# Modulated RWKV-7 mixing block followed by a gated convolutional feed-forward layer

A Trainium2 kernel in Tile, and a series of changes to it. Each change is traced through the code, then its result is given.

Weights stream through `unit` as 128×128 tiles, are split into high and low halves by ScalarE and VectorE, and each product is three matmuls in `mm3`. Every `mm3` ends with `tick()`, which advances the generators in `sides`, so that the recurrence (`stage1`, `inverse`, `transfer`, `chain`, `norm`) is traced between the projection matmuls. PSUM is eight tags `b0` to `b7` with one slot each, shared by projections and recurrence; the scratch tiles of `c2` have one or two slots. Data order comes from generated semaphores, while the order in which tiles of a tag get their slots is the order of the traced first writes. The sets `taken`, `bonused`, `grammed` and `normed` hold back a trace until the readers of an earlier tile have been traced.

## The kernel

This version passes the check below.

~~~python
from contextlib import ExitStack
import numpy as np
import concourse.bacc as bacc
import concourse.bass as bass
import concourse.tile as tile
from concourse import mybir
from concourse.bass_utils import run_bass_kernel_spmd
F32 = mybir.dt.float32
F32R = mybir.dt.float32r
AF = mybir.ActivationFunctionType
ALU = mybir.AluOpType
T = 512
P = 128
HD = 64
NC = T // HD
CH = 8
KAPPA = float(np.exp(-0.5))
RMS_EPS = 1e-6
GN_EPS = 64e-5
VEC_D = ["b0", "b1", "b2", "b3", "b4", "b5", "t0", "t1", "t2", "t3", "t4", "t5", "npre", "npost", "fpre", "fpost",
         "mu0", "mu1", "mu2", "mu3", "mu4", "mu5", "w0", "a0", "kk", "ka", "rk", "lnw", "lnb", "c"]
VI = {n: i for i, n in enumerate(VEC_D)}
class Cfg:
    def __init__(self, D, F, LW, LA, LG):
        self.D, self.F, self.LW, self.LA, self.LG = D, F, LW, LA, LG
        self.KT = D // P
        self.FT = F // P
        self.GT = LG // P
        self.units = plan(self)
        self.nchunks = -(-len(self.units) // CH)
def out_passes(kt):
    sizes = []
    while kt:
        s = 8 if kt >= 10 else (6 if kt >= 8 else min(kt, 2))
        sizes.append(s)
        kt -= s
    return sizes
def plan(g):
    KT, FT, GT = g.KT, g.FT, g.GT
    u = []
    nv0 = min(3, KT - 2) if KT > 2 else 0
    for kt in range(KT):
        u += [("w1", kt, 0), ("a1", kt, 0)] + [("g1", kt, j) for j in range(GT)]
        u += [("v", kt, b) for b in range(nv0)]
    for b in range(nv0, KT - 2):
        u += [("v", kt, b) for kt in range(KT)]
    u += [("v", kt, b) for kt in range(KT) for b in (KT - 2, KT - 1)]
    for b in range(KT - 2):
        u += [("k", kt, b) for kt in range(KT // 2)] + [("w2", 0, b), ("a2", 0, b)]
        u += [("k", kt, b) for kt in range(KT // 2, KT)]
    u += [(n, 0, KT - 2) for n in ("w2", "a2")]
    u += [("k", kt, b) for kt in range(KT) for b in (KT - 2, KT - 1)]
    u += [(n, 0, KT - 1) for n in ("w2", "a2")]
    for b in range(KT):
        u += [("r", kt, b) for kt in range(KT)]
        if b:
            u += [("g2", j, b - 1) for j in range(GT)]
    u += [("g2", j, KT - 1) for j in range(GT)]
    w0 = min(6, KT // 2)
    u += [("wo", kt, b) for b in (0, 1) for kt in range(w0)]
    u += [("wo", kt, b) for kt in range(w0, KT) for b in (0, 1)]
    for b in range(2, KT):
        u += [("wo", kt, b) for kt in range(KT)]
    nf = min(2, FT)
    u += [("fi", kt, q * FT + j) for kt in range(KT) for j in range(nf) for q in (0, 1)]
    for j in range(nf, FT):
        u += [("fi", kt, q * FT + j) for q in (0, 1) for kt in range(KT)]
    b0 = 0
    for n in out_passes(KT):
        u += [("fo", f, b) for f in range(FT) for b in range(b0, b0 + n)]
        b0 += n
    return u
def consts():
    i = np.arange(P)
    col = {}
    parts = []
    def add(name, a):
        col[name] = (sum(p.shape[1] for p in parts), a.shape[1])
        parts.append(a.astype(np.float32))
    h, m = i // HD, i % HD
    j = np.arange(HD)
    add("id64", (m[:, None] == j[None]).astype(np.float32))
    add("bo", (h[:, None] == h[None]).astype(np.float32))
    add("bo64", (h[:, None] == h[None]) / 64.0)
    add("cen", np.eye(P) - (h[:, None] == h[None]) / 64.0)
    strict = (j[None] < m[:, None]).astype(np.float32)
    add("m1", np.concatenate([strict, np.ones((P, HD)), strict], 1))
    incl = (m[:, None] <= j[None]).astype(np.float32)
    one = np.ones((P, HD), np.float32)
    hA = (h == 0)[:, None]
    add("m2", np.concatenate([np.where(hA, one, incl), np.where(hA, incl, one)], 1))
    add("mq0", np.concatenate([np.where(hA, one, incl), one], 1))
    add("mq1", np.concatenate([one, np.where(hA, incl, one)], 1))
    sc = np.ones((P, T), np.float32)
    sc[:, ::HD] = 0
    add("scan", sc)
    add("sel", (i % 32 == 0).astype(np.float32)[:, None])
    return np.concatenate(parts, 1), col
CONST, CCOL = consts()
def body(ctx, tc, g, ap):
    nc = tc.nc
    KT, FT, GT, D = g.KT, g.FT, g.GT, g.D
    V, S, G, PE = nc.vector, nc.scalar, nc.gpsimd, nc.tensor
    PSUM, DRAM = bass.MemoryType.PSUM, bass.MemoryType.DRAM
    cp = ctx.enter_context(tc.tile_pool(name="cp", bufs=1))
    wp = ctx.enter_context(tc.tile_pool(name="wp", bufs=1))
    pp = ctx.enter_context(tc.tile_pool(name="pp", bufs=1, space=PSUM))
    dp = ctx.enter_context(tc.tile_pool(name="dp", bufs=1, space=DRAM))
    def bank(i, shape=(P, T)):
        return pp.tile(list(shape), F32, tag=f"b{i}", name=f"bk{i}")
    def dram(name, shape):
        return dp.tile(list(shape), F32, tag=name, name=name)
    vec = cp.tile([P, len(VEC_D), KT], F32, name="vec")
    S.dma_start(vec, ap["vec"])
    fvec = cp.tile([P, 4, 2 * FT], F32, name="fvec")
    S.dma_start(fvec, ap["fvec"])
    ones = cp.tile([P, P], F32, name="ones")
    V.memset(ones, 1.0)
    def vc(name, kt):
        return vec[:, VI[name], kt:kt + 1]
    eps_r = cp.tile([P, 1], F32, name="eps_r")
    V.memset(eps_r, RMS_EPS)
    eps_g = cp.tile([P, 1], F32, name="eps_g")
    V.memset(eps_g, GN_EPS)
    bt = cp.tile([P, 6, KT], F32, name="bt")
    V.tensor_tensor(bt, vec[:, 0:6, :], vec[:, 6:12, :], ALU.add)
    oka = cp.tile([P, KT], F32, name="oka")
    V.tensor_scalar(oka, vec[:, VI["ka"], :], -1.0, 1.0, ALU.mult, ALU.add)
    csig = cp.tile([P, KT], F32, name="csig")
    S.activation(csig, vec[:, VI["c"], :], AF.Sigmoid)
    cs = cp.tile([P, KT], F32, name="cs")
    V.tensor_tensor(cs, csig, vec[:, VI["c"], :], ALU.mult)
    shm = cp.tile([P, KT], F32, name="shm")
    sm = cp.tile([P, KT], F32, name="sm")
    mods = {q: cp.tile([P, KT], F32, name=f"mod{q}") for q in (2, 3, 4, 5)}
    wst = {"load": 0, "split": 0, "use": 0, "raw": {}, "half": {}}
    def w_load():
        c = wst["load"]
        if c >= g.nchunks:
            return
        r = wp.tile([P, CH * P], F32, tag="wr", name="wr", bufs=3)
        nc.sync.dma_start(r, ap["w"][c])
        wst["raw"][c] = r
        wst["load"] = c + 1
    def w_split():
        h = wst["split"]
        c, o = h // 2, (h % 2) * (CH // 2) * P
        if c >= g.nchunks:
            return
        n = CH // 2 * P
        r = wst["raw"][c][:, o:o + n]
        hi = wp.tile([P, n], F32R, tag="wh", name="wh", bufs=4)
        lo = wp.tile([P, n], F32R, tag="wl", name="wl", bufs=4)
        S.copy(hi, r)
        V.tensor_tensor(lo, r, hi.bitcast(F32), ALU.subtract)
        wst["half"][h] = (hi, lo)
        wst["split"] = h + 1
    def unit(*key):
        i = wst["use"]
        assert g.units[i] == key, (i, g.units[i], key)
        h = i // (CH // 2)
        while wst["load"] < min(g.nchunks, h // 2 + 3):
            w_load()
        while wst["split"] <= min(2 * g.nchunks - 1, h + 2):
            w_split()
        hi, lo = wst["half"][h]
        o = (i % (CH // 2)) * P
        wst["use"] = i + 1
        return hi[:, o:o + P], lo[:, o:o + P]
    sides, fast, urgent = [], [], []
    nt = [0]
    def tick():
        nt[0] += 1
        for s in list(sides):
            for _ in range(2 if s in fast and nt[0] % 2 else 1):
                if s in urgent:
                    with tc.high_priority(HURRY):
                        end = next(s, "end")
                else:
                    end = next(s, "end")
                if end == "end":
                    sides.remove(s)
                    break
    def drain(*gens):
        while any(s in sides for s in gens):
            tick()
    def mm3(out, key, x, start, stop, m=P, kp=P):
        wh, wl = unit(*key)
        xh, xl = x
        PE.matmul(out, wh[0:kp, 0:m], xh[0:kp], start=start, stop=False)
        PE.matmul(out, wh[0:kp, 0:m], xl[0:kp], start=False, stop=False)
        PE.matmul(out, wl[0:kp, 0:m], xh[0:kp], start=False, stop=stop)
        tick()
    def split(pool, src, tag, bufs, parts=P, tagl=None):
        hi = pool.tile([P, T], F32R, tag=tag + "h", name=tag + "h", bufs=bufs)
        lo = pool.tile([P, T], F32R, tag=tag + "l", name=tag + "l", bufs=bufs)
        S.copy(hi[0:parts], src)
        V.tensor_tensor(lo[0:parts], src, hi[0:parts].bitcast(F32), ALU.subtract)
        return hi, lo
    def rstd(pool, acc, b, name):
        ps = bank(b)
        PE.matmul(ps, ones, acc, start=True, stop=True)
        return rstd_of(pool, ps, name)
    def rstd_of(pool, ps, name):
        r = pool.tile([P, T], F32, tag=name, name=name)
        S.activation(r, ps, AF.Ln, bias=eps_r, scale=1.0 / D)
        S.activation(r, r, AF.Exp, scale=-0.5)
        return r
    def exps(after, *acts):
        with tc.issue_after(after.ins):
            last = S.preload_act_table_set("natural_log_exp_and_others")
        for a in acts:
            with tc.issue_after(last.ins):
                last = S.activation(*a[0], **a[1])
        return last
    HURRY = 300
    URG = False
    XB = KT + 1
    xp = ctx.enter_context(tc.tile_pool(name="xp", bufs=1))
    early = ExitStack()
    kp_ = early.enter_context(tc.tile_pool(name="kcp", bufs=1))
    cst = kp_.tile([P, CONST.shape[1]], F32, name="cst")
    S.dma_start(cst, ap["cst"])
    def K(name):
        o, n = CCOL[name]
        return cst[:, o:o + n]
    lp = early.enter_context(tc.tile_pool(name="lp", bufs=1))
    d_th, d_al = dram("d_th", (P, T)), dram("d_al", (P, T))
    d_sg = [dram(f"d_sg{j}", (P, T)) for j in range(GT)]
    d_xk = [dram(f"d_xk{i}", (P, T)) for i in range(KT)]
    d_xr = [dram(f"d_xr{i}", (P, T)) for i in range(KT)]
    d_v = [dram(f"d_v{i}", (P, T)) for i in range(KT)]
    d_vt = [dram(f"d_vt{i}", (T, P)) for i in range(KT)]
    d_y = [dram(f"d_y{i}", (P, T)) for i in range(KT)]
    d_x1 = [dram(f"d_x1{i}", (P, T)) for i in range(KT)]
    hp_stack = ExitStack()
    hp = hp_stack.enter_context(tc.tile_pool(name="hp", bufs=1))
    h_t = [hp.tile([P, T + 1], F32, tag=f"h{k}", name=f"h{k}") for k in range(KT)]
    s1 = ExitStack()
    sp = s1.enter_context(tc.tile_pool(name="sp", bufs=1))
    crep = sp.tile([P, KT, 32], F32, name="crep")
    V.tensor_copy(crep, cs.unsqueeze(2).to_broadcast([P, KT, 32]))
    ada_q = {}
    def ada_load(kt):
        if kt < KT:
            hs = []
            hk = -(-KT // 2)
            for q in range(0, KT, hk):
                t = sp.tile([P, hk, 2 * P], F32, tag="ada", name="ada", bufs=3)
                n = min(hk, KT - q)
                nc.sync.dma_start(t[:, 0:n], ap["ada1"][kt, :, q:q + n])
                hs += [t[:, i] for i in range(n)]
            ada_q[kt] = hs
    acc = sp.tile([P, T], F32, name="acc")
    for kt in range(KT):
        nc.sync.dma_start(h_t[kt][:, 1:T + 1], ap["xT"][kt])
    ada_load(0)
    ada_load(1)
    for kt in range(KT):
        xt = h_t[kt][:, 1:T + 1]
        if kt == 0:
            S.activation(acc, xt, AF.Square)
        else:
            sq = sp.tile([P, T], F32, tag="xn", name="sq", bufs=3)
            S.activation(sq, xt, AF.Square)
            V.tensor_tensor(acc, acc, sq, ALU.add)
    rs1 = rstd(sp, acc, 0, "rs1")
    def gemv(kt):
        if kt >= KT:
            return
        ps = bank(7)
        rows = ada_q.pop(kt)
        for q in range(KT):
            j = q % 4
            PE.matmul(ps[32 * j:32 * j + 32, 0:2 * P], crep[:, q], rows[q], start=q < 4, stop=q >= KT - 4)
        ev = sp.tile([P, 2 * P], F32, tag="ev", name="ev", bufs=2)
        n = min(4, KT) * 32
        S.copy(ev[0:n], ps[0:n, 0:2 * P])
        ada_q[("ev", kt)] = (ev, n)
    def gsel(kt):
        if kt >= KT:
            return
        ev, n = ada_q.pop(("ev", kt))
        ps = bank(7)
        for q in range(2):
            PE.matmul(ps[:, q:q + 1], ev[0:n, q * P:(q + 1) * P], K("sel")[0:n], start=True, stop=True)
        V.tensor_tensor(shm[:, kt:kt + 1], ps[:, 0:1], bt[:, 0, kt:kt + 1], ALU.add)
        V.tensor_tensor(sm[:, kt:kt + 1], ps[:, 1:2], bt[:, 1, kt:kt + 1], ALU.add)
        V.tensor_scalar(sm[:, kt:kt + 1], sm[:, kt:kt + 1], 1.0, vc("npre", kt), ALU.add, ALU.mult)
    def hslot():
        return (xp.tile([P, T], F32R, tag="xh", name="xh", bufs=XB), xp.tile([P, T], F32R, tag="xl", name="xl", bufs=XB))
    def split_to(hl, src):
        S.copy(hl[0], src)
        V.tensor_tensor(hl[1], src, hl[0].bitcast(F32), ALU.subtract)
        return hl
    nv0 = min(3, KT - 2) if KT > 2 else 0
    lbank = [bank(0), bank(1)] + [bank(2 + j) for j in range(GT)]
    vbank = [bank(4 + j) for j in range(nv0)]
    xv = [None] * KT
    xxs = {}
    def pre(kt):
        if kt >= KT:
            return
        h = h_t[kt]
        xn = sp.tile([P, T], F32, tag="xn", name="xn", bufs=3)
        G.tensor_tensor(xn, h[:, 1:T + 1], rs1, ALU.mult)
        V.memset(h[:, 0:1], 0.0)
        S.activation(h[:, 1:T + 1], xn, AF.Identity, bias=shm[:, kt:kt + 1], scale=sm[:, kt:kt + 1])
        xxs[kt] = sp.tile([P, T], F32, tag="xx", name="xx", bufs=2)
        G.tensor_tensor(xxs[kt], h[:, 0:T], h[:, 1:T + 1], ALU.subtract)
    gemv(0)
    gsel(0)
    pre(0)
    gemv(1)
    gsel(1)
    for kt in range(KT):
        ada_load(kt + 2)
        h, xx = h_t[kt], xxs.pop(kt)
        pre(kt + 1)
        def mixed(m):
            t = sp.tile([P, T], F32, tag="xm", name="xm", bufs=4)
            V.scalar_tensor_tensor(t, xx, vc(f"mu{m}", kt), h[:, 1:T + 1], ALU.mult, ALU.add)
            return t
        st, en = kt == 0, kt == KT - 1
        gemv(kt + 2)
        xw = split(sp, mixed(3), "t", 2)
        mm3(lbank[0][0:g.LW], ("w1", kt, 0), xw, st, en, m=g.LW)
        xa = split(sp, mixed(4), "t", 2)
        mm3(lbank[1][0:g.LA], ("a1", kt, 0), xa, st, en, m=g.LA)
        xg = split(sp, mixed(5), "t", 2)
        for j in range(GT):
            mm3(lbank[2 + j], ("g1", kt, j), xg, st, en)
        xv[kt] = split_to(hslot(), mixed(2))
        gsel(kt + 2)
        for j in range(nv0):
            mm3(vbank[j], ("v", kt, j), xv[kt], st, en)
    for src, n, fn, dst in [(lbank[0], g.LW, AF.Tanh, d_th), (lbank[1], g.LA, AF.Copy, d_al)] + [
            (lbank[2 + j], P, AF.Sigmoid, d_sg[j]) for j in range(GT)]:
        t = sp.tile([P, T], F32, tag="xm", name="lr", bufs=4)
        S.activation(t[0:n], src[0:n], fn)
        G.dma_start(dst[0:n], t[0:n])
    s1.close()
    def ada_jobs(pool, vis, bk, pace, KS=2):
        QC = min(512, D)
        nb = QC // P
        todo = [(vi, q, k0) for vi in vis for q in range(D // QC) for k0 in range(0, KT, KS)]
        got = {}
        done = []
        def fetch(i):
            if i < len(todo):
                vi, q, k0 = todo[i]
                got[i] = pool.tile([P, KS, QC], F32, tag="js", name="js", bufs=2)
                nc.sync.dma_start(got[i], ap["ada2"][vi - 2, q, :, k0:k0 + KS])
        def finish():
            vi, q, a = done.pop()
            ps = bank(bk)
            for b in range(nb):
                PE.matmul(ps[:, b:b + 1], a[:, b * P:(b + 1) * P], ones[:, 0:1], start=True, stop=True)
            V.tensor_tensor(mods[vi][:, q * nb:(q + 1) * nb], ps[:, 0:nb], bt[:, vi, q * nb:(q + 1) * nb], ALU.add)
        fetch(0)
        fetch(1)
        yield
        t = 0
        for n, (vi, q, k0) in enumerate(todo):
            if k0 == 0:
                a = pool.tile([P, QC], F32, tag="ja", name="ja", bufs=1)
            w = got.pop(n)
            for i in range(KS):
                k = k0 + i
                if k == 0:
                    V.tensor_scalar(a, w[:, i], cs[:, k:k + 1], None, ALU.mult)
                else:
                    V.scalar_tensor_tensor(a, w[:, i], cs[:, k:k + 1], a, ALU.mult, ALU.add)
                if i == KS - 1:
                    fetch(n + 2)
                if k0 >= KT // 2 and done:
                    finish()
                t += 1
                yield
                if t % pace[0] < pace[1]:
                    yield
            if k0 + KS >= KT:
                done.append((vi, q, a))
        for _ in range(6):
            yield
        finish()
    vp_stack = ExitStack()
    vp = vp_stack.enter_context(tc.tile_pool(name="vp", bufs=1))
    def v_out(ps, b):
        vs = vp.tile([P, T], F32, tag="vs", name="vs", bufs=2)
        S.copy(vs, ps)
        G.dma_start(d_v[b], vs)
        yield
        tp = bank(2 + b % 2)
        for q in range(T // P):
            PE.matmul(tp[:, q * P:(q + 1) * P], vs[:, q * P:(q + 1) * P], K("cen"), start=True, stop=True)
        vt = vp.tile([P, T // P, P], F32, tag="vt", name="vt", bufs=2)
        V.tensor_copy(vt, tp.rearrange("p (q c) -> p q c", c=P))
        G.dma_start(d_vt[b].rearrange("(q p) c -> p q c", p=P), vt)
        yield
    def x_rest():
        for kt in range(KT):
            h = h_t[kt]
            xx = vp.tile([P, T], F32, tag="xx", name="xx", bufs=2)
            V.tensor_tensor(xx, h[:, 0:T], h[:, 1:T + 1], ALU.subtract)
            for m, d in ((1, d_xk), (0, d_xr)):
                t = vp.tile([P, T], F32, tag=f"xm{m}", name="xm", bufs=2)
                V.scalar_tensor_tensor(t, xx, vc(f"mu{m}", kt), h[:, 1:T + 1], ALU.mult, ALU.add)
                G.dma_start(d[kt], t)
                yield
    xrest = x_rest()
    sides.append(xrest)
    jobs = ada_jobs(vp, (4,), 7, (4, 1), 1)
    vouts = [v_out(vbank[j], j) for j in range(nv0)]
    for o in vouts:
        next(o)
    sides += vouts
    def kinner(name, b, x, ps):
        for kt in range(KT):
            mm3(ps, (name, kt, b), x[kt], kt == 0, kt == KT - 1)
        return ps
    for b in range(nv0, KT - 2):
        ps = kinner("v", b, xv, bank(b % 2))
        o = v_out(ps, b)
        next(o)
        sides.append(o)
        if xrest not in sides and jobs is not None:
            sides.append(jobs)
            xk_jobs, jobs = jobs, None
    drain(xrest)
    def next_x(dst, x, kt):
        t = lp.tile([P, T], F32, tag="rl", name="rl", bufs=3)
        nc.sync.dma_start(t, dst[kt])
        x[kt] = split_to(hslot(), t)
    def kouter(name, blocks, banks, x, after=None):
        ps = [bank(b) for b in banks]
        for kt in range(KT):
            for i, b in enumerate(blocks):
                mm3(ps[i], (name, kt, b), x[kt], kt == 0, kt == KT - 1)
            if after:
                after(kt)
        return ps
    xk = [None] * KT
    pv = kouter("v", (KT - 2, KT - 1), (0, 1), xv, lambda kt: next_x(d_xk, xk, kt))
    vl = [v_out(pv[i], KT - 2 + i) for i in range(2)]
    for o in vl:
        next(o)
    for o in vl:
        for _ in o:
            pass
    drain(xk_jobs)
    vp_stack.close()
    hp_stack.close()
    lop = early.enter_context(tc.tile_pool(name="lop", bufs=1))
    ip = early.enter_context(tc.tile_pool(name="ip", bufs=1))
    ss_stack = ExitStack()
    pool_of = [ss_stack.enter_context(tc.tile_pool(name="scn1", bufs=1))]
    def c2(tag, bufs=1, shape=(P, NC, HD)):
        return pool_of[0].tile(list(shape), F32, tag=tag, name=tag, bufs=bufs)
    BND = [c2(f"bnd{i}", 1, (P, NC, 3, HD)) for i in range(2)]
    AB = c2("Ab", 1, (P, NC, P))
    V.memset(AB, 0.0)
    for t in BND:
        V.tensor_copy(t[:, :, 1], K("id64").unsqueeze(1).to_broadcast([P, NC, HD]))
    lor = {}
    def lora_load(name, d, n):
        t = lp.tile([P, T], F32, tag="rl", name="rl", bufs=3)
        nc.sync.dma_start(t[0:n], d[0:n])
        lor[name] = split(lop, t[0:n], "lo" + name[-1], 1, n)
    lora_load("w0", d_th, g.LW)
    lora_load("w1", d_al, g.LA)
    d_bnd = [dram(f"d_bnd{i}", (P, NC, 3, HD)) for i in range(KT)]
    d_gs = [dram(f"d_gs{i}", (P, NC, 3 * HD)) for i in range(KT)]
    d_e = [dram(f"d_e{i}", (P, NC, HD)) for i in range(KT)]
    d_kp = [dram(f"d_kp{i}", (P, NC, HD)) for i in range(KT)]
    BP = 4 if KT % 4 == 0 else 2
    NB = KT // BP
    BLK = BP * 32
    d_tn = [dram(f"d_tn{i}", (BP, 2, 2, NC, 32, 32)) for i in range(NB)]
    d_tt = [dram(f"d_tt{i}", (BP, 2, 2, NC, 32, 32)) for i in range(NB)]
    HV = (slice(0, HD), slice(HD, P))
    def flat(t):
        return t.rearrange("p c i -> p (c i)")
    def stage1(p, kps, zps):
        kf = kps
        sw = c2("sw")
        S.activation(flat(sw), zps[0], AF.Sigmoid, bias=vc("w0", p))
        a = c2("a")
        S.activation(flat(a), zps[1], AF.Sigmoid, bias=vc("a0", p))
        sq = c2("sq")
        sqi = S.activation(flat(sq), kf, AF.Square, scale=vc("kk", p))
        yield
        ssp = bank(4)
        PE.matmul(ssp, K("bo"), flat(sq), start=True, stop=True)
        csu = c2("cs")
        V.tensor_tensor_scan(flat(csu), K("scan"), flat(sw), 0.0, ALU.mult, ALU.add)
        E = c2("v", 2, (P, NC, HD + 1))
        V.memset(E[:, :, 0:1], 1.0)
        yield
        Ei = c2("Ei")
        exps(sqi, ((E[:, :, 1:HD + 1], csu, AF.Exp), dict(scale=-KAPPA)), ((Ei, csu, AF.Exp), dict(scale=KAPPA)))
        f = c2("sw")
        V.tensor_scalar(flat(f), flat(a), vc("ka", p), oka[:, p:p + 1], ALU.mult, ALU.add)
        rs = c2("sq")
        V.tensor_scalar(flat(rs), ssp, 1e-24, None, ALU.max)
        yield
        S.activation(rs, rs, AF.Ln)
        S.activation(rs, rs, AF.Exp, scale=-0.5)
        kp = c2("kp")
        V.tensor_tensor(flat(kp), flat(f), kf, ALU.mult)
        G.dma_start(d_kp[p], kp)
        G.dma_start(d_e[p], E[:, :, 1:HD + 1])
        bnd = BND[p % 2]
        yield
        kk = c2("kkn")
        V.scalar_tensor_tensor(flat(kk), kf, vc("kk", p), flat(rs), ALU.mult, ALU.mult)
        for i, hv in enumerate(HV):
            V.tensor_tensor(bnd[hv, :, 2 - 2 * i], kp[hv], Ei[hv], ALU.mult)
        yield
        for i, hv in enumerate(HV):
            V.scalar_tensor_tensor(AB[hv, :, HD - i * HD:P - i * HD], kk[hv], -1.0, E[hv, :, 0:HD], ALU.mult, ALU.mult)
        b = c2("cs")
        V.tensor_tensor(flat(b), flat(kk), flat(a), ALU.mult)
        for i, hv in enumerate(HV):
            V.tensor_tensor(bnd[hv, :, 2 * i], b[hv], Ei[hv], ALU.mult)
        G.dma_start(d_bnd[p], bnd)
        yield
        gs = c2("big", 1, (P, NC, 3 * HD))
        for c0 in range(0, NC, 2):
            gp = bank(5 + (c0 // 2) % 2, (P, 2, 3 * HD))
            for c in (c0, c0 + 1):
                PE.matmul(gp[:, c - c0], AB[:, c], bnd[:, c].rearrange("p s i -> p (s i)"), start=True, stop=True)
            V.tensor_tensor(gs[:, c0:c0 + 2], gp, K("m1").unsqueeze(1).to_broadcast([P, 2, 3 * HD]), ALU.mult)
            yield
        G.dma_start(d_gs[p], gs)
        yield
    def inverse(n):
        A = ip.tile([P, 32, 32], F32, tag="ia", name="ia")
        X = ip.tile([P, 32, 32], F32, tag="ix", name="ix")
        t = ip.tile([P, 32 * 8 + 16], F32, tag="it", name="it")
        for _ in range(8):
            yield
        for q in range(BP):
            for h in range(2):
                for d in range(2):
                    o = ((q * 2 + h) * 2 + d) * NC
                    f = 2 * HD * (1 - h) + d * 32
                    src = d_gs[n * BP + q][h * HD + d * 32:h * HD + d * 32 + 32, :, f:f + 32]
                    nc.sync.dma_start(A[o:o + NC], src.rearrange("t c j -> c t j"))
            yield
        V.memset(X[0:BLK], 0.0)
        Xf = X.rearrange("p i j -> p (i j)")
        V.memset(Xf[0:BLK, 0:1024:33], 1.0)
        for _ in range(8):
            yield
        for j in range(31):
            m, w = 31 - j, j + 1
            tv = t[0:BLK, 0:m * w].rearrange("p (i q) -> p i q", q=w)
            V.tensor_tensor(tv, A[0:BLK, j + 1:32, j:j + 1].to_broadcast([BLK, m, w]),
                            X[0:BLK, j:j + 1, 0:w].to_broadcast([BLK, m, w]), ALU.mult)
            V.tensor_tensor(X[0:BLK, j + 1:32, 0:w], X[0:BLK, j + 1:32, 0:w], tv, ALU.add)
            yield
        V.tensor_copy(A[0:BLK], X[0:BLK].rearrange("p i j -> p j i"))
        fl = "a h d c i j -> (a h d c) i j"
        G.dma_start(d_tn[n].rearrange(fl), X[0:BLK])
        G.dma_start(d_tt[n].rearrange(fl), A[0:BLK])
        yield
    def load_a(p):
        n, q = p // BP, p % BP
        rhs = c2("rhs", 1, (P, NC, P))
        ab = c2("sw", 1, (P, NC, 32))
        for i, hv in enumerate(HV):
            nc.sync.dma_start(rhs[hv], d_gs[p][hv, :, HD * i:HD * i + P])
            o = 2 * HD * (1 - i)
            nc.sync.dma_start(ab[i * HD + 32:i * HD + 64], d_gs[p][i * HD + 32:i * HD + 64, :, o:o + 32])
        tn = c2("tn", 1, (P, NC, 32))
        for h in range(2):
            nc.sync.dma_start(tn[h * HD:h * HD + 32], d_tn[n][q, h, 0].rearrange("c i j -> i c j"))
            for d in range(2):
                o = h * HD + d * 32
                nc.sync.dma_start(TT[o:o + 32, :, o:o + 32], d_tt[n][q, h, d].rearrange("c i j -> i c j"))
        return rhs, ab, tn
    def load_b(p):
        for i, hv in enumerate(HV):
            nc.sync.dma_start(BH[hv, :, HD - i * HD:P - i * HD], d_bnd[p][hv, :, 2 * i])
        E = c2("Ei")
        nc.sync.dma_start(E, d_e[p])
        kp = c2("kp")
        nc.sync.dma_start(kp, d_kp[p])
        return E, kp
    def load_v(p, h):
        t = svs[h] = c2(f"sv{h}", 1, (P, NC // 2, 2, HD))
        vt = d_vt[p][h * T // 2:(h + 1) * T // 2].rearrange("(c t) (h i) -> h t c i", t=HD, i=HD)
        nc.sync.dma_start(t[HD:P, :, 0], vt[0])
        nc.sync.dma_start(t[0:HD, :, 1], vt[1])
        if h == 0:
            V.memset(t[0:HD, 0, 0], 0.0)
            V.memset(t[HD:P, 0, 1], 0.0)
    def solve(p):
        rhs, ab, tn = ld_a.pop(p)
        up = bank(3, (P, NC, 32))
        us = c2("us", 1, (P, NC, 32))
        for c in range(NC):
            for h in range(2):
                lo = slice(h * HD + 32, h * HD + 64)
                PE.matmul(up[h * HD:h * HD + 32, c], ab[lo, c], TT[lo, c, lo], start=True, stop=True)
        S.copy(us[0:32], up[0:32])
        S.copy(us[64:96], up[64:96])
        yield
        yield
        wz = bank(3, (P, NC, 32))
        for c in range(NC):
            for h in range(2):
                hi = slice(h * HD, h * HD + 32)
                PE.matmul(wz[hi, c], tn[hi, c], us[hi, c], start=True, stop=True)
        V.tensor_copy(TT[0:32, :, 32:64], wz[0:32])
        V.tensor_copy(TT[64:96, :, 96:128], wz[64:96])
        yield
        yield
        for c0 in (0, 4):
            hb = bank(3, (P, 4, P))
            for c in range(c0, c0 + 4):
                PE.matmul(hb[:, c - c0], TT[:, c], rhs[:, c], start=True, stop=True)
            cp_ = V.tensor_copy if c0 else S.copy
            cp_(LH[0][HV[1], c0:c0 + 4], hb[HV[1]])
            cp_(LH[1][HV[0], c0:c0 + 4], hb[HV[0]])
            yield
            yield
        if p + 1 < KT:
            ld_a[p + 1] = load_a(p + 1)
    def transfer():
        for p in range(KT):
            while not queue:
                yield
            while p >= 2 and p - 2 not in bonused:
                yield
            rsb = queue.pop(0)
            E, kp = ld_b.pop(p)
            v = c2("v")
            nc.sync.dma_start(v, d_v[p])
            el = c2("el", 2, (P, NC))
            V.tensor_copy(el, E[:, :, HD - 1])
            for i, hv in enumerate(HV):
                V.tensor_tensor(RI[hv, i], rsb[hv], E[hv], ALU.mult)
                S.copy(RH[i][hv, i], RI[hv, i])
            yield
            rkr = c2("sq")
            V.scalar_tensor_tensor(flat(rkr), flat(rsb), vc("rk", p), flat(kp), ALU.mult, ALU.mult)
            taken.add(p)
            yield
            for c0 in (0, 4):
                gb = bank(3, (P, 4, 2, HD))
                for c in range(c0, c0 + 4):
                    PE.matmul(gb[:, c - c0], BH[:, c], RI[:, :, c], start=True, stop=True)
                for i in range(2):
                    o = HV[1 - i]
                    V.tensor_tensor(RH[i][o, :, c0:c0 + 4].rearrange("p q c i -> p c q i"), gb[o],
                                    K("m2")[o].rearrange("p (q i) -> p q i", i=HD).unsqueeze(1).to_broadcast([HD, 4, 2, HD]), ALU.mult)
                yield
                yield
            grammed.add(p)
            bb = bank(2)
            PE.matmul(bb, K("bo"), flat(rkr), start=True, stop=True)
            bv = c2("bv", 2)
            V.tensor_tensor(flat(bv), bb, flat(v), ALU.mult)
            yield
            qzs = [None, None]
            for h in range(2):
                while at[0] < 8 * (p - 1) + 4 + 4 * h:
                    yield
                qzs[h] = [c2(f"qz{i}{h}", 1, (P, 2, NC // 2, HD)) for i in range(2)]
                for i in range(2):
                    qb = bank(4 + i, (P, 4, 2, HD))
                    for c in range(4):
                        PE.matmul(qb[:, c], LH[i][:, 4 * h + c], RH[i][:, :, 4 * h + c], start=True, stop=True)
                    V.tensor_tensor(qzs[h][i].rearrange("p q c i -> p c q i"), qb,
                                    K(f"mq{i}").rearrange("p (q i) -> p q i", i=HD).unsqueeze(1).to_broadcast([P, 4, 2, HD]), ALU.mult)
                    yield
                ready[(p, h)] = (qzs[h], el, bv)
            if p + 1 < KT:
                for i, hv in enumerate(HV):
                    nc.sync.dma_start(LH[i][hv, :, HD - i * HD:P - i * HD], d_bnd[p + 1][hv, :, 2 - 2 * i])
                ld_b[p + 1] = load_b(p + 1)
                yield from solve(p + 1)
    def chain():
        for p in range(KT):
            yp = bank((1, 7)[p % 2])
            for c in range(NC):
                while (p, c // 4) not in ready:
                    yield
                qz, el, bv = ready[(p, c // 4)]
                sv, q = svs[c // 4][:, c % 4], c % 4
                if c < NC - 1:
                    sb = bank(6, (P, HD))
                    for i, hv in enumerate(HV):
                        PE.matmul(sb[hv], qz[i][:, 1 - i, q], sv[:, i], start=True, stop=True)
                    sn = svs[(c + 1) // 4][:, (c + 1) % 4]
                    for i, hv in enumerate(HV):
                        if c % 2:
                            V.tensor_scalar(sn[hv, i], sb[hv], el[hv, c:c + 1], None, ALU.mult)
                        else:
                            S.activation(sn[hv, i], sb[hv], AF.Copy, scale=el[hv, c:c + 1])
                for i, hv in enumerate(HV):
                    PE.matmul(yp[hv, c * HD:(c + 1) * HD], sv[:, i], qz[i][:, i, q], start=True, stop=True)
                at[0] += 1
                if c % 4 == 3 and p + 1 < KT:
                    load_v(p + 1, c // 4)
                yield
                yield
            tail = norm(p, yp, bv)
            next(tail)
            sides.append(tail)
            urgent.append(tail)
    def norm(p, yp, bv):
        sqy = c2("sqy")
        sqi = S.activation(flat(sqy), yp, AF.Square)
        yield
        vb = bank(2)
        PE.matmul(vb, K("bo64"), flat(sqy), start=True, stop=True)
        rs = c2("sqy")
        exps(sqi, ((flat(rs), vb, AF.Ln), dict(bias=eps_g)), ((rs, rs, AF.Exp), dict(scale=-0.5)))
        yield
        cen = rs
        V.scalar_tensor_tensor(flat(cen), yp, vc("lnw", p), flat(rs), ALU.mult, ALU.mult)
        V.scalar_tensor_tensor(flat(cen), flat(bv), vc("lnb", p), flat(cen), ALU.add, ALU.add)
        bonused.add(p)
        while p not in zgs:
            yield
        y = c2("y")
        V.tensor_tensor(flat(y), flat(cen), flat(zgs.pop(p)), ALU.mult)
        G.dma_start(d_y[p], flat(y))
        normed.add(p)
    def lora2(p):
        zw, za = bank(2), bank(3)
        mm3(zw, ("w2", 0, p), lor["w0"], True, True, kp=g.LW)
        mm3(za, ("a2", 0, p), lor["w1"], True, True, kp=g.LA)
        return zw, za
    inv = [inverse(n) for n in range(NB)]
    begun = set()
    def invert_ready(done):
        for n in range(NB):
            if n not in begun and done >= (n + 1) * BP:
                begun.add(n)
                sides.append(inv[n])
    s1_of = None
    for b in range(KT - 2):
        ps = bank(b % 2)
        for kt in range(KT):
            if kt == KT // 2:
                z = lora2(b)
            mm3(ps, ("k", kt, b), xk[kt], kt == 0, kt == KT - 1)
        if s1_of is not None:
            drain(s1_of)
        invert_ready(b)
        s1_of = stage1(b, ps, z)
        next(s1_of)
        sides.append(s1_of)
    if s1_of is not None:
        drain(s1_of)
    z = lora2(KT - 2)
    xr = [None] * KT
    pk = kouter("k", (KT - 2, KT - 1), (0, 1), xk, lambda kt: next_x(d_xr, xr, kt))
    s1_of = stage1(KT - 2, pk[0], z)
    next(s1_of)
    z = lora2(KT - 1)
    def last_two():
        yield from s1_of
        yield from stage1(KT - 1, pk[1], z)
    s1_last = last_two()
    sides.append(s1_last)
    fast.append(s1_last)
    for j in range(GT):
        lora_load("g" + str(j), d_sg[j], P)
    zgs = {}
    yx = [None] * KT
    def gate(p):
        while len(normed) < p - 1:
            tick()
        zg = bank(2)
        for j in range(GT):
            mm3(zg, ("g2", j, p), lor["g" + str(j)], j == 0, j == GT - 1)
        zgs[p] = c2("zg", 2)
        S.copy(flat(zgs[p]), zg)
    ld_a, ld_b = {}, {}
    queue, normed, bonused, taken, grammed = [], set(), set(), set(), set()
    svs, at, ready = [None, None], [0], {}
    s2_a, s2_b = transfer(), chain()
    for b in range(KT):
        ps = bank(0 if b else 7)
        for kt in range(KT):
            mm3(ps, ("r", kt, b), xr[kt], kt == 0, kt == KT - 1)
            if b == KT - 1 and kt < KT - 3:
                next_x(d_y, yx, kt)
        if b:
            gate(b - 1)
        else:
            drain(s1_last)
            invert_ready(KT)
            ss_stack.close()
            pool_of[0] = ss_stack.enter_context(tc.tile_pool(name="scn2", bufs=1))
            jp = pool_of[0]
            TT = c2("tt", 1, (P, NC, P))
            V.memset(TT, 0.0)
            BH = c2("bh", 1, (P, NC, P))
            V.memset(BH, 0.0)
            RI = c2("ri", 1, (P, 2, NC, HD))
            LH = [c2(f"lh{i}", 1, (P, NC, P)) for i in range(2)]
            RH = [c2(f"rh{i}", 1, (P, 2, NC, HD)) for i in range(2)]
            for i, hv in enumerate(HV):
                idb = K("id64")[hv].unsqueeze(1).to_broadcast([HD, NC, HD])
                V.tensor_copy(LH[i][hv, :, i * HD:i * HD + HD], idb)
                V.tensor_copy(RH[i][hv, 1 - i], idb)
                V.tensor_copy(RI[hv, 1 - i], idb)
            drain(inv[0])
            ld_a[0], ld_b[0] = load_a(0), load_b(0)
            for i, hv in enumerate(HV):
                nc.sync.dma_start(LH[i][hv, :, HD - i * HD:P - i * HD], d_bnd[0][hv, :, 2 - 2 * i])
            for _ in solve(0):
                pass
            load_v(0, 0)
            load_v(0, 1)
            sides.extend((s2_a, s2_b))
            if URG:
                urgent.extend((s2_a, s2_b))
        drain(inv[min(b + 1, KT - 1) // BP])
        while len(taken) < b - 1:
            tick()
        rsb = c2("rsb", 2)
        S.copy(flat(rsb), ps)
        queue.append(rsb)
    gate(KT - 1)
    po = [bank(0), None]
    w0 = min(6, KT // 2)
    for kt in range(w0):
        if yx[kt] is None:
            next_x(d_y, yx, kt)
        mm3(po[0], ("wo", kt, 0), yx[kt], kt == 0, False)
    while len(grammed) < KT:
        tick()
    po[1] = bank(3)
    for kt in range(w0):
        mm3(po[1], ("wo", kt, 1), yx[kt], kt == 0, False)
    for kt in range(w0, KT):
        if kt + 2 < KT and yx[kt + 2] is None and kt + 3 < KT:
            next_x(d_y, yx, kt + 2)
        if kt == KT - 2:
            next_x(d_y, yx, kt)
        if kt == KT - 1:
            drain(s2_a, s2_b)
            while len(normed) < KT:
                tick()
            next_x(d_y, yx, kt)
        for i in range(2):
            mm3(po[i], ("wo", kt, i), yx[kt], kt == 0, kt == KT - 1)
    ss_stack.close()
    early.close()
    os_ = ExitStack()
    op = os_.enter_context(tc.tile_pool(name="op", bufs=1))
    gm, sf, gf = (cp.tile([P, KT], F32, name=n) for n in ("gm", "sf", "gf"))
    V.tensor_scalar(sf, mods[4], 1.0, None, ALU.add)
    V.tensor_tensor(sf, sf, vec[:, VI["fpre"], :], ALU.mult)
    yo = [None] * KT
    def block_out(pool, b, ps, acc, dst, scale, tag="osq"):
        S.activation(dst, ps, AF.Copy, scale=scale)
        if b == 0:
            S.activation(acc, ps, AF.Square)
        else:
            sq = pool.tile([P, T], F32, tag=tag, name="osq", bufs=2)
            S.activation(sq, ps, AF.Square)
            V.tensor_tensor(acc, acc, sq, ALU.add)
    jobs = ada_jobs(op, (3, 2), 7, (4, 0), 1)
    sides.append(jobs)
    acc1 = op.tile([P, T], F32, name="acc1")
    for b in range(KT):
        ps = po[b] if b < 2 else kinner("wo", b, yx, bank(2 + b % 2))
        yo[b] = op.tile([P, T], F32, tag=f"yo{b}", name="yo")
        block_out(op, b, ps, acc1, yo[b], 1.0)
    drain(jobs)
    V.tensor_tensor(gm, mods[2], vec[:, VI["npost"], :], ALU.mult)
    rs2 = rstd(op, acc1, 4, "rs2")
    s2p = bank(5)
    for kt in range(KT):
        xt = op.tile([P, T], F32, tag="xt", name="xt", bufs=6)
        nc.sync.dma_start(xt, ap["xT"][kt])
        V.scalar_tensor_tensor(yo[kt], yo[kt], gm[:, kt:kt + 1], rs2, ALU.mult, ALU.mult)
        V.tensor_tensor(yo[kt], yo[kt], xt, ALU.add)
        G.dma_start(d_x1[kt], yo[kt])
        sq = op.tile([P, T], F32, tag="osq", name="osq", bufs=2)
        S.activation(sq, yo[kt], AF.Square)
        PE.matmul(s2p, ones, sq, start=kt == 0, stop=kt == KT - 1)
    rs3 = rstd_of(op, s2p, "rs3")
    h2 = []
    for kt in range(KT):
        t = op.tile([P, T], F32, tag="ht", name="ht", bufs=2)
        V.tensor_tensor(t, yo[kt], rs3, ALU.mult)
        u = op.tile([P, T], F32, tag="hu", name="hu", bufs=2)
        S.activation(u, t, AF.Identity, bias=mods[3][:, kt:kt + 1], scale=sf[:, kt:kt + 1])
        h2.append(split_to(hslot(), u))
    os_.close()
    ap_ = ctx.enter_context(tc.tile_pool(name="actp", bufs=1))
    act = [None] * FT
    def conv(ps, c, tag):
        u = ap_.tile([P, T], F32, tag=tag, name=tag, bufs=2)
        S.activation(u, ps, AF.Identity, bias=fvec[:, 3, c:c + 1], scale=fvec[:, 2, c:c + 1])
        V.scalar_tensor_tensor(u[:, 1:T], ps[:, 0:T - 1], fvec[:, 1, c:c + 1], u[:, 1:T], ALU.mult, ALU.add)
        V.scalar_tensor_tensor(u[:, 2:T], ps[:, 0:T - 2], fvec[:, 0, c:c + 1], u[:, 2:T], ALU.mult, ALU.add)
        return u
    def hidden(j, pg, pv):
        ug = conv(pg, j, "ug")
        S.activation(ug, ug, AF.Silu)
        uv = conv(pv, FT + j, "uv")
        act[j] = ap_.tile([P, T], F32, tag=f"act{j}", name="act")
        V.tensor_tensor(act[j], ug, uv, ALU.mult)
    nf = min(2, FT)
    pf = [bank(i) for i in range(2 * nf)]
    for kt in range(KT):
        for j in range(nf):
            for q in range(2):
                mm3(pf[2 * j + q], ("fi", kt, q * FT + j), h2[kt], kt == 0, kt == KT - 1)
    for j in range(nf):
        hidden(j, pf[2 * j], pf[2 * j + 1])
    nb = 4
    jobs = ada_jobs(ap_, (5,), 7, (8, 7), 1)
    sides.append(jobs)
    for j in range(nf, FT):
        pq = []
        for q in range(2):
            ps = bank(nb % 7)
            nb += 1
            pq.append(kinner("fi", q * FT + j, h2, ps))
        hidden(j, *pq)
    drain(jobs)
    V.tensor_tensor(gf, mods[5], vec[:, VI["fpost"], :], ALU.mult)
    acc2 = ap_.tile([P, T], F32, name="acc2")
    fo = [None] * KT
    b0 = 0
    for n in out_passes(KT):
        pf = [bank((nb + i) % 8) for i in range(n)]
        nb += n
        ahl = {}
        for f in range(FT):
            for e in range(f, min(f + 3, FT)):
                if e not in ahl:
                    ahl[e] = split_to(hslot(), act[e])
            for i in range(n):
                mm3(pf[i], ("fo", f, b0 + i), ahl[f], f == 0, f == FT - 1)
            del ahl[f]
        for i in range(n):
            b = b0 + i
            fo[b] = xp.tile([P, T], F32, tag="xh" if b % 2 else "xl", name="fo", bufs=XB)
            block_out(ap_, b, pf[i], acc2, fo[b], gf[:, b:b + 1], "ug")
        b0 += n
    rs4 = rstd(ap_, acc2, nb % 8, "rs4")
    for kt in range(KT):
        xt = ap_.tile([P, T], F32, tag=f"act{kt % FT}", name="x1t")
        nc.sync.dma_start(xt, d_x1[kt])
        V.tensor_tensor(fo[kt], fo[kt], rs4, ALU.mult)
        V.tensor_tensor(xt, fo[kt], xt, ALU.add)
        nc.sync.dma_start(ap["out"][kt], xt)
WMAP = [("w1", "rwkv_w1"), ("a1", "rwkv_a1"), ("g1", "rwkv_g1"), ("w2", "rwkv_w2"), ("a2", "rwkv_a2"), ("g2", "rwkv_g2"),
        ("wo", "rwkv_w_o"), ("fi", "ffn_w_in"), ("fo", "ffn_w_out")]
def layout(x):
    D, F = x["x"].shape[-1], x["ffn_w_out"].shape[1]
    g = Cfg(D, F, x["rwkv_w1"].shape[2], x["rwkv_a1"].shape[2], x["rwkv_g1"].shape[2])
    KT, FT = g.KT, g.FT
    w = {s: x[n][0] for s, n in WMAP}
    w["r"], w["k"], w["v"] = x["rwkv_w_rkv"][0]
    tiles = np.zeros((g.nchunks * CH, P, P), np.float32)
    for i, (n, r, c) in enumerate(g.units):
        t = w[n][r * P:(r + 1) * P, c * P:(c + 1) * P]
        tiles[i, :t.shape[0], :t.shape[1]] = t
    a = {"w": np.ascontiguousarray(tiles.reshape(g.nchunks, CH, P, P).transpose(0, 2, 1, 3).reshape(g.nchunks, P, CH * P))}
    ada = x["ada_w"].reshape(KT, P, 6, KT, P)
    a["ada1"] = np.ascontiguousarray(ada[:, :, 0:2].transpose(3, 1, 0, 2, 4).reshape(KT, P, KT, 2 * P))
    q = min(512, D)
    a["ada2"] = np.ascontiguousarray(
        x["ada_w"].reshape(KT, P, 6, D // q, q)[:, :, 2:].transpose(2, 3, 1, 0, 4))
    cols = list(x["ada_b"].reshape(6, D)) + list(x["ada_table"][0].reshape(6, D))
    cols += [x[n][0] for n in ("norm_mix_pre", "norm_mix_post", "norm_ffn_pre", "norm_ffn_post")]
    cols += list(x["rwkv_mu"][0])
    cols += [x[n][0].reshape(D) for n in ("rwkv_w0", "rwkv_a0", "rwkv_k_k", "rwkv_k_a", "rwkv_r_k", "rwkv_ln_w", "rwkv_ln_b")]
    cols += [x["c"][0]]
    a["vec"] = np.ascontiguousarray(np.stack(cols).reshape(len(VEC_D), KT, P).transpose(2, 0, 1))
    f = np.concatenate([x["ffn_conv_w"][0], x["ffn_conv_b"]], 0)
    a["fvec"] = np.ascontiguousarray(f.reshape(4, 2 * FT, P).transpose(2, 0, 1))
    a["xT"] = np.ascontiguousarray(x["x"][0].T.reshape(KT, P, T))
    a["cst"] = CONST
    return g, a
def kernel(**inputs):
    g, arrays = layout({n: np.asarray(v) for n, v in inputs.items()})
    nc = bacc.Bacc("TRN2", target_bir_lowering=False, num_devices=1)
    ap = {n: nc.dram_tensor(n, v.shape, mybir.dt.from_np(v.dtype), kind="ExternalInput").ap() for n, v in arrays.items()}
    ap["out"] = nc.dram_tensor("out", (g.KT, P, T), F32, kind="ExternalOutput").ap()
    with tile.TileContext(nc, schedule_with_timeline_sim=True) as tc:
        with ExitStack() as ctx:
            body(ctx, tc, g, ap)
    r = run_bass_kernel_spmd(nc, [arrays], core_ids=[0])
    out = r.results[0]["out"]
    return np.ascontiguousarray(out.reshape(g.D, T).T)[None]
~~~

## The check

Each version is built for the chip and then run in the instruction-level simulator with its race detector on. The run must end, and the outputs must be finite and agree with the reference within bounds. A version can fail by a data race (a PSUM bank conflict among them), a semaphore race, a deadlock, NaN or inf, wrong values, a read of memory that it has not written, or a refusal by the build. The simulator fills memory that was never written with NaN and refuses most reads of bytes that still belong to an earlier tile. Tile gives a tile its slot at its first write; tiles of one tag take their slots in the order in which the code first writes them, while other ready work may be reordered; a deadlock over slots is found when the kernel is built.

## Change 1, to the kernel above

~~~diff
--- before.py
+++ after.py
@@ -56,9 +56,7 @@
         if b:
             u += [("g2", j, b - 1) for j in range(GT)]
     u += [("g2", j, KT - 1) for j in range(GT)]
-    w0 = min(6, KT // 2)
-    u += [("wo", kt, b) for b in (0, 1) for kt in range(w0)]
-    u += [("wo", kt, b) for kt in range(w0, KT) for b in (0, 1)]
+    u += [("wo", kt, b) for kt in range(KT) for b in (0, 1)]
     for b in range(2, KT):
         u += [("wo", kt, b) for kt in range(KT)]
     nf = min(2, FT)
@@ -89,8 +87,7 @@
     one = np.ones((P, HD), np.float32)
     hA = (h == 0)[:, None]
     add("m2", np.concatenate([np.where(hA, one, incl), np.where(hA, incl, one)], 1))
-    add("mq0", np.concatenate([np.where(hA, one, incl), one], 1))
-    add("mq1", np.concatenate([one, np.where(hA, incl, one)], 1))
+    add("mq", np.concatenate([np.where(hA, one, incl), np.where(hA, incl, one)], 1))
     sc = np.ones((P, T), np.float32)
     sc[:, ::HD] = 0
     add("scan", sc)
@@ -214,7 +211,7 @@
                 last = S.activation(*a[0], **a[1])
         return last
     HURRY = 300
-    URG = False
+    URG = True
     XB = KT + 1
     xp = ctx.enter_context(tc.tile_pool(name="xp", bufs=1))
     early = ExitStack()
@@ -658,7 +655,6 @@
                                     K("m2")[o].rearrange("p (q i) -> p q i", i=HD).unsqueeze(1).to_broadcast([HD, 4, 2, HD]), ALU.mult)
                 yield
                 yield
-            grammed.add(p)
             bb = bank(2)
             PE.matmul(bb, K("bo"), flat(rkr), start=True, stop=True)
             bv = c2("bv", 2)
@@ -674,7 +670,7 @@
                     for c in range(4):
                         PE.matmul(qb[:, c], LH[i][:, 4 * h + c], RH[i][:, :, 4 * h + c], start=True, stop=True)
                     V.tensor_tensor(qzs[h][i].rearrange("p q c i -> p c q i"), qb,
-                                    K(f"mq{i}").rearrange("p (q i) -> p q i", i=HD).unsqueeze(1).to_broadcast([P, 4, 2, HD]), ALU.mult)
+                                    K("m2").rearrange("p (q i) -> p q i", i=HD).unsqueeze(1).to_broadcast([P, 4, 2, HD]), ALU.mult)
                     yield
                 ready[(p, h)] = (qzs[h], el, bv)
             if p + 1 < KT:
@@ -782,7 +778,7 @@
         zgs[p] = c2("zg", 2)
         S.copy(flat(zgs[p]), zg)
     ld_a, ld_b = {}, {}
-    queue, normed, bonused, taken, grammed = [], set(), set(), set(), set()
+    queue, normed, bonused, taken = [], set(), set(), set()
     svs, at, ready = [None, None], [0], {}
     s2_a, s2_b = transfer(), chain()
     for b in range(KT):
@@ -829,18 +825,8 @@
         S.copy(flat(rsb), ps)
         queue.append(rsb)
     gate(KT - 1)
-    po = [bank(0), None]
-    w0 = min(6, KT // 2)
-    for kt in range(w0):
-        if yx[kt] is None:
-            next_x(d_y, yx, kt)
-        mm3(po[0], ("wo", kt, 0), yx[kt], kt == 0, False)
-    while len(grammed) < KT:
-        tick()
-    po[1] = bank(3)
-    for kt in range(w0):
-        mm3(po[1], ("wo", kt, 1), yx[kt], kt == 0, False)
-    for kt in range(w0, KT):
+    po = [bank(0), bank(3)]
+    for kt in range(KT):
         if kt + 2 < KT and yx[kt + 2] is None and kt + 3 < KT:
             next_x(d_y, yx, kt + 2)
         if kt == KT - 2:
~~~

This merges the two passes over the first `wo` blocks into one loop, drops the `grammed` wait, masks `qzs` with `m2` instead of `mq0`/`mq1`, and sets `URG` to True. Two things are to be checked: whether every `bank(3)` tile of `transfer` and `solve` is first written before `po[1]`, and whether `m2` keeps every entry that `qz[0][:, 1]` and `qz[1][:, 0]` must carry.

While `queue` holds an entry, `transfer` spends 19 ticks from the `up` of one `solve` to the `up` of the next; `chain` needs 16 per pair, so it waits on `ready`. Count from the `up` of `solve(KT - 2)`. `chain` ends pair KT - 3 on tick 12, `norm` enters it in `normed` on tick 16, and `gate(KT - 1)`, which for KT = 16 and GT = 2 is reached after tick 11, stops waiting. The two `g2` calls and the first `wo` call tick 17, 18 and 19, and 19 traces `up` of `solve(KT - 1)`. Then `po[1]` is first written; `wz` follows on tick 21.

Tag `b3` has one slot, so `wz` waits for `po[1]`. `po[1]` is held until its matmul with `yx[KT - 1]`, which needs `d_y[KT - 1]`, hence `norm`, `chain`, `hb` and `wz`. The circle is closed.

`m2` has `incl` on rows 0:64 of its second block and rows 64:128 of its first, so `qz[0][:, 1]` and `qz[1][:, 0]`, the dense state transition, lose entries with m > j. Those wrong values need a run; the slot circle stops the build first.

Verdict: it deadlocks.

Result: the version deadlocked.

~~~text
DeadlockException: Deadlock detected!
Tile bk3_10440 (needed by I-10441, InstMatmult from kernel.py::612) is waiting for a slot of tag 'b3' of pool 'pp' (bufs=1); all of that tag's slots are held by bk3_10389.
Tile wr_10944 (needed by I-10945, InstDMACopy from kernel.py::139) is waiting for a slot of tag 'wr' (without tag= or offset=, a tile's tag is its name) of pool 'wp' (bufs=3); all of that tag's slots are held by wr_10715, wr_10820, wr_10880.
Tile wh_10852 (needed by I-10854, InstTensorCopy from kernel.py::151) is waiting for a slot of tag 'wh' (without tag= or offset=, a tile's tag is its name) of pool 'wp' (bufs=4); all of that tag's slots are held by wh_10673, wh_10717, wh_10753, wh_10822.
If the tiles on a line above must be live at the same time, raise bufs= for their tag or give some of them another tag.
[cut]
~~~

## Change 2, to the kernel above

~~~diff
--- before.py
+++ after.py
@@ -214,7 +214,7 @@
                 last = S.activation(*a[0], **a[1])
         return last
     HURRY = 300
-    URG = False
+    URG = True
     XB = KT + 1
     xp = ctx.enter_context(tc.tile_pool(name="xp", bufs=1))
     early = ExitStack()
@@ -631,8 +631,6 @@
     def transfer():
         for p in range(KT):
             while not queue:
-                yield
-            while p >= 2 and p - 2 not in bonused:
                 yield
             rsb = queue.pop(0)
             E, kp = ld_b.pop(p)
~~~

This removes `transfer`'s wait on `bonused` and sets `URG` to True, so `transfer` and `chain` are traced under `tc.high_priority(HURRY)`. Two things are to be checked: whether the remaining waits on `at[0]` place `norm(p - 2)`'s uses of `bank(2)` and `bv` ahead of `transfer`'s `bb` and `bv` for `p`, and whether the raised priority leaves no circular wait over slots shared with `mm3` and `gate`.

Let t be the tick on which `chain` ends pair p - 2 and `at[0]` becomes 8(p - 1). After two yields it starts `norm(p - 2)` on t + 2; `vb` in `bank(2)` is traced on t + 3, the read of `bv` on t + 4. `transfer`, in pair p - 1 with h = 1, needs that same `at[0]`, so it passes on t + 1 or later. `solve(p)` begins two ticks after, and `bb` comes 14 ticks after that, on t + 17 or later. The removed loop always found its entry present.

`tc.high_priority(HURRY)` changes priority, while tiles of one tag keep code order. `gate(p)` waits for p - 1 entries in `normed`, so the reader of `zgs[p - 2]` is traced before `zg`, for two slots. `taken` puts `rkr`, last reader of `rsb` b - 2, before `rsb` b. `grammed` puts the last `gb` before `po[1]`. `w_split` gives half h + 2 the slot of h - 2, whose matmuls are already traced. Each of these slots thus waits only on earlier lines, and since the removed loop never yielded, the traced order of every tag is that of the kernel above.

Verdict: it passes the check.

Result: the version passed the check.

## Change 3, on top of change 2

~~~diff
--- before.py
+++ after.py
@@ -56,9 +56,7 @@
         if b:
             u += [("g2", j, b - 1) for j in range(GT)]
     u += [("g2", j, KT - 1) for j in range(GT)]
-    w0 = min(6, KT // 2)
-    u += [("wo", kt, b) for b in (0, 1) for kt in range(w0)]
-    u += [("wo", kt, b) for kt in range(w0, KT) for b in (0, 1)]
+    u += [("wo", kt, b) for kt in range(KT) for b in (0, 1)]
     for b in range(2, KT):
         u += [("wo", kt, b) for kt in range(KT)]
     nf = min(2, FT)
@@ -89,8 +87,7 @@
     one = np.ones((P, HD), np.float32)
     hA = (h == 0)[:, None]
     add("m2", np.concatenate([np.where(hA, one, incl), np.where(hA, incl, one)], 1))
-    add("mq0", np.concatenate([np.where(hA, one, incl), one], 1))
-    add("mq1", np.concatenate([one, np.where(hA, incl, one)], 1))
+    add("mq", np.concatenate([np.where(hA, one, incl), np.where(hA, incl, one)], 1))
     sc = np.ones((P, T), np.float32)
     sc[:, ::HD] = 0
     add("scan", sc)
@@ -214,7 +211,7 @@
                 last = S.activation(*a[0], **a[1])
         return last
     HURRY = 300
-    URG = True
+    URG = False
     XB = KT + 1
     xp = ctx.enter_context(tc.tile_pool(name="xp", bufs=1))
     early = ExitStack()
@@ -644,7 +641,6 @@
             yield
             rkr = c2("sq")
             V.scalar_tensor_tensor(flat(rkr), flat(rsb), vc("rk", p), flat(kp), ALU.mult, ALU.mult)
-            taken.add(p)
             yield
             for c0 in (0, 4):
                 gb = bank(3, (P, 4, 2, HD))
@@ -656,7 +652,6 @@
                                     K("m2")[o].rearrange("p (q i) -> p q i", i=HD).unsqueeze(1).to_broadcast([HD, 4, 2, HD]), ALU.mult)
                 yield
                 yield
-            grammed.add(p)
             bb = bank(2)
             PE.matmul(bb, K("bo"), flat(rkr), start=True, stop=True)
             bv = c2("bv", 2)
@@ -672,7 +667,7 @@
                     for c in range(4):
                         PE.matmul(qb[:, c], LH[i][:, 4 * h + c], RH[i][:, :, 4 * h + c], start=True, stop=True)
                     V.tensor_tensor(qzs[h][i].rearrange("p q c i -> p c q i"), qb,
-                                    K(f"mq{i}").rearrange("p (q i) -> p q i", i=HD).unsqueeze(1).to_broadcast([P, 4, 2, HD]), ALU.mult)
+                                    K("m2").rearrange("p (q i) -> p q i", i=HD).unsqueeze(1).to_broadcast([P, 4, 2, HD]), ALU.mult)
                     yield
                 ready[(p, h)] = (qzs[h], el, bv)
             if p + 1 < KT:
@@ -721,7 +716,6 @@
         cen = rs
         V.scalar_tensor_tensor(flat(cen), yp, vc("lnw", p), flat(rs), ALU.mult, ALU.mult)
         V.scalar_tensor_tensor(flat(cen), flat(bv), vc("lnb", p), flat(cen), ALU.add, ALU.add)
-        bonused.add(p)
         while p not in zgs:
             yield
         y = c2("y")
@@ -772,15 +766,13 @@
     zgs = {}
     yx = [None] * KT
     def gate(p):
-        while len(normed) < p - 1:
-            tick()
         zg = bank(2)
         for j in range(GT):
             mm3(zg, ("g2", j, p), lor["g" + str(j)], j == 0, j == GT - 1)
         zgs[p] = c2("zg", 2)
         S.copy(flat(zgs[p]), zg)
     ld_a, ld_b = {}, {}
-    queue, normed, bonused, taken, grammed = [], set(), set(), set(), set()
+    queue, normed = [], set()
     svs, at, ready = [None, None], [0], {}
     s2_a, s2_b = transfer(), chain()
     for b in range(KT):
@@ -821,24 +813,12 @@
             if URG:
                 urgent.extend((s2_a, s2_b))
         drain(inv[min(b + 1, KT - 1) // BP])
-        while len(taken) < b - 1:
-            tick()
         rsb = c2("rsb", 2)
         S.copy(flat(rsb), ps)
         queue.append(rsb)
     gate(KT - 1)
-    po = [bank(0), None]
-    w0 = min(6, KT // 2)
-    for kt in range(w0):
-        if yx[kt] is None:
-            next_x(d_y, yx, kt)
-        mm3(po[0], ("wo", kt, 0), yx[kt], kt == 0, False)
-    while len(grammed) < KT:
-        tick()
-    po[1] = bank(3)
-    for kt in range(w0):
-        mm3(po[1], ("wo", kt, 1), yx[kt], kt == 0, False)
-    for kt in range(w0, KT):
+    po = [bank(0), bank(3)]
+    for kt in range(KT):
         if kt + 2 < KT and yx[kt + 2] is None and kt + 3 < KT:
             next_x(d_y, yx, kt + 2)
         if kt == KT - 2:
~~~

This removes the `taken`, `grammed` and `gate` waits and the set `bonused`, on which nothing waits any more, merges the first `wo` passes, masks `qzs` with `m2`, and sets `URG` to False. Two things are to be checked: whether `gate`'s `zg` in `bank(2)` never precedes the `vb` that must free an earlier `zgs` slot, and whether all `bank(3)` tiles of `transfer` and `solve` are first written before `po[1]`.

`zg` of `gate(KT - 1)` fills the one slot of `b2`, and its copy needs one of the two `zg` slots, held by `zgs[KT - 3]` and `zgs[KT - 2]`. `norm(KT - 3)` frees the first, after its `vb` in `bank(2)`. No wait ties these: each `r` block gives KT + GT ticks, while `transfer` takes 19 per pair. With KT = 16 and GT = 2, `zg` is written after 270 ticks, `bb` of pair 14 on tick 273 and `vb` of pair 13 on 274. `bb` and `vb` stand behind `zg`, `zg` waits for `zgs[13]`, and `zgs[13]` waits for `vb`: a circle.

In the same count `po[1]` is first written after 273 ticks and `up` of `solve(15)` on 278. `b3` has one slot, kept by `po[1]` until its product with `yx[15]`; that needs `norm(15)`, hence `up`. This is a second circle.

`m2` also zeroes state-transition entries with m > j in `qz[0][:, 1]` and `qz[1][:, 0]`, but wrong values need a run, and the build already stops.

Verdict: it deadlocks.

Result: the version deadlocked.

~~~text
DeadlockException: Deadlock detected!
Tile v_10546 (needed by I-10547, InstDMACopy from kernel.py::635) is waiting for a slot of tag 'v' (without tag= or offset=, a tile's tag is its name) of pool 'scn2' (bufs=1); all of that tag's slots are held by v_10265.
Tile sq_10564 (needed by I-10565, InstTensorScalarPtr from kernel.py::643) is waiting for a slot of tag 'sq' (without tag= or offset=, a tile's tag is its name) of pool 'scn2' (bufs=1); all of that tag's slots are held by sq_10283.
Tile bk2_10346 (needed by I-10347, InstMatmult from kernel.py::656) is waiting for a slot of tag 'b2' of pool 'pp' (bufs=1); all of that tag's slots are held by bk2_10314.
[cut]
~~~

## Change 4, on top of change 2

~~~diff
--- before.py
+++ after.py
@@ -56,9 +56,7 @@
         if b:
             u += [("g2", j, b - 1) for j in range(GT)]
     u += [("g2", j, KT - 1) for j in range(GT)]
-    w0 = min(6, KT // 2)
-    u += [("wo", kt, b) for b in (0, 1) for kt in range(w0)]
-    u += [("wo", kt, b) for kt in range(w0, KT) for b in (0, 1)]
+    u += [("wo", kt, b) for kt in range(KT) for b in (0, 1)]
     for b in range(2, KT):
         u += [("wo", kt, b) for kt in range(KT)]
     nf = min(2, FT)
@@ -89,8 +87,7 @@
     one = np.ones((P, HD), np.float32)
     hA = (h == 0)[:, None]
     add("m2", np.concatenate([np.where(hA, one, incl), np.where(hA, incl, one)], 1))
-    add("mq0", np.concatenate([np.where(hA, one, incl), one], 1))
-    add("mq1", np.concatenate([one, np.where(hA, incl, one)], 1))
+    add("mq", np.concatenate([np.where(hA, one, incl), np.where(hA, incl, one)], 1))
     sc = np.ones((P, T), np.float32)
     sc[:, ::HD] = 0
     add("scan", sc)
@@ -632,6 +629,8 @@
         for p in range(KT):
             while not queue:
                 yield
+            while p >= 2 and p - 2 not in bonused:
+                yield
             rsb = queue.pop(0)
             E, kp = ld_b.pop(p)
             v = c2("v")
@@ -644,7 +643,6 @@
             yield
             rkr = c2("sq")
             V.scalar_tensor_tensor(flat(rkr), flat(rsb), vc("rk", p), flat(kp), ALU.mult, ALU.mult)
-            taken.add(p)
             yield
             for c0 in (0, 4):
                 gb = bank(3, (P, 4, 2, HD))
@@ -656,7 +654,6 @@
                                     K("m2")[o].rearrange("p (q i) -> p q i", i=HD).unsqueeze(1).to_broadcast([HD, 4, 2, HD]), ALU.mult)
                 yield
                 yield
-            grammed.add(p)
             bb = bank(2)
             PE.matmul(bb, K("bo"), flat(rkr), start=True, stop=True)
             bv = c2("bv", 2)
@@ -672,7 +669,7 @@
                     for c in range(4):
                         PE.matmul(qb[:, c], LH[i][:, 4 * h + c], RH[i][:, :, 4 * h + c], start=True, stop=True)
                     V.tensor_tensor(qzs[h][i].rearrange("p q c i -> p c q i"), qb,
-                                    K(f"mq{i}").rearrange("p (q i) -> p q i", i=HD).unsqueeze(1).to_broadcast([P, 4, 2, HD]), ALU.mult)
+                                    K("m2").rearrange("p (q i) -> p q i", i=HD).unsqueeze(1).to_broadcast([P, 4, 2, HD]), ALU.mult)
                     yield
                 ready[(p, h)] = (qzs[h], el, bv)
             if p + 1 < KT:
@@ -772,15 +769,13 @@
     zgs = {}
     yx = [None] * KT
     def gate(p):
-        while len(normed) < p - 1:
-            tick()
-        zg = bank(2)
+        zg = bank(1)
         for j in range(GT):
             mm3(zg, ("g2", j, p), lor["g" + str(j)], j == 0, j == GT - 1)
         zgs[p] = c2("zg", 2)
         S.copy(flat(zgs[p]), zg)
     ld_a, ld_b = {}, {}
-    queue, normed, bonused, taken, grammed = [], set(), set(), set(), set()
+    queue, normed, bonused = [], set(), set()
     svs, at, ready = [None, None], [0], {}
     s2_a, s2_b = transfer(), chain()
     for b in range(KT):
@@ -821,24 +816,12 @@
             if URG:
                 urgent.extend((s2_a, s2_b))
         drain(inv[min(b + 1, KT - 1) // BP])
-        while len(taken) < b - 1:
-            tick()
         rsb = c2("rsb", 2)
         S.copy(flat(rsb), ps)
         queue.append(rsb)
     gate(KT - 1)
-    po = [bank(0), None]
-    w0 = min(6, KT // 2)
-    for kt in range(w0):
-        if yx[kt] is None:
-            next_x(d_y, yx, kt)
-        mm3(po[0], ("wo", kt, 0), yx[kt], kt == 0, False)
-    while len(grammed) < KT:
-        tick()
-    po[1] = bank(3)
-    for kt in range(w0):
-        mm3(po[1], ("wo", kt, 1), yx[kt], kt == 0, False)
-    for kt in range(w0, KT):
+    po = [bank(0), bank(3)]
+    for kt in range(KT):
         if kt + 2 < KT and yx[kt + 2] is None and kt + 3 < KT:
             next_x(d_y, yx, kt + 2)
         if kt == KT - 2:
~~~

This restores the `bonused` wait, removes the `taken`, `grammed` and `gate` waits, moves `zg` to `bank(1)`, merges the first `wo` passes, and masks `qzs` with `m2`. Two things are to be checked: whether every `bank(3)` tile of `transfer` and `solve` is first written before `po[1]`, and whether `zg` and `chain`'s `yp` can alternate in `bank(1)` without a circular wait.

After `queue.append(rsb)` for the last pair, GT ticks of `gate(KT - 1)` and one of the first `wo` call precede the first write of `po[1]`: 3 when GT = 2. `transfer` needs at least five ticks from that append to its second `gb`, so a `bank(3)` tile is left over. More is left: `solve(1)` starts on tick 12 and each pair takes 19, against KT + GT per `r` block. For KT = 16, `po[1]` comes after 273 ticks, `up` of `solve(15)` on 278. `up` waits for the one slot of `b3`; `po[1]` keeps it until its matmul with `yx[15]`, which needs `norm(15)`, `chain`, `hb` and `up`. The circle is closed.

For q < 15, `zg` is written after 18q + 16 ticks and `yp` of pair q - 2 on 19q - 28, which is earlier; `zg` of 15 needs pair 13, in `bank(7)`. `bank(1)` alternates safely.

`m2` also zeroes entries with m > j in `qz[0][:, 1]` and `qz[1][:, 0]`; wrong values need a run, and the build stops first.

Verdict: it deadlocks.

Result: the version deadlocked.

~~~text
DeadlockException: Deadlock detected!
Tile bk3_10426 (needed by I-10428, InstMatmult from kernel.py::603) is waiting for a slot of tag 'b3' of pool 'pp' (bufs=1); all of that tag's slots are held by bk3_10336.
Tile wr_10944 (needed by I-10945, InstDMACopy from kernel.py::139) is waiting for a slot of tag 'wr' (without tag= or offset=, a tile's tag is its name) of pool 'wp' (bufs=3); all of that tag's slots are held by wr_10694, wr_10820, wr_10880.
Tile wh_10852 (needed by I-10854, InstTensorCopy from kernel.py::151) is waiting for a slot of tag 'wh' (without tag= or offset=, a tile's tag is its name) of pool 'wp' (bufs=4); all of that tag's slots are held by wh_10620, wh_10696, wh_10732, wh_10822.
If the tiles on a line above must be live at the same time, raise bufs= for their tag or give some of them another tag.
[cut]
~~~

## Change 5, to the kernel above

~~~diff
--- before.py
+++ after.py
@@ -613,7 +613,7 @@
             for h in range(2):
                 hi = slice(h * HD, h * HD + 32)
                 PE.matmul(wz[hi, c], tn[hi, c], us[hi, c], start=True, stop=True)
-        V.tensor_copy(TT[0:32, :, 32:64], wz[0:32])
+        S.copy(TT[0:32, :, 32:64], wz[0:32])
         V.tensor_copy(TT[64:96, :, 96:128], wz[64:96])
         yield
         yield
~~~

This moves the copy of `wz[0:32]` into `TT[0:32, :, 32:64]` from the vector engine to the scalar engine, leaving the other half where it was. Two things are to be checked: whether the `hb` matmuls read `TT[:, c]` only after both engines' copies have landed, and whether the two engines' reads of `wz` in `bank(3)` are kept apart as PSUM requires.

The PE writes `wz` on partitions 0:32 and 64:96. `S.copy` moves the first range into `TT[0:32, :, 32:64]`, `V.tensor_copy` the second into `TT[64:96, :, 96:128]`; the targets share no byte, and `load_a` writes only the diagonal 32×32 blocks. `PE.matmul(hb[:, c - c0], TT[:, c], rhs[:, c], start=True, stop=True)` reads all 128 partitions, so it overlaps both writes. The tracked dependencies give it a wait on one ScalarE and one VectorE completion. Both copies in turn wait for the previous pair's `hb` matmuls, which read `TT`.

`wz` covers 8 × 32 × 4 = 1,024 bytes of a 2 KiB bank. "PSUM — Partial Sum Buffer" in the Trainium skill states that two engines collide in the same bank and the same 32-partition quadrant, and run clean in different quadrants. Partitions 0:32 are quadrant 0 and 64:96 quadrant 2, so the two reads may coincide. `hb`, next in the single slot of `b3`, gets it once both reads are done. No tile is added, so the order of slots is unchanged.

Verdict: it passes the check.

Result: the version passed the check.
